# A change to a kernel

A Trainium2 kernel in Tile. Each change is traced through the code before it is run; then its result is given, and at the end why.

## The inputs

From the reference program:

~~~python
D_MODEL = 1024
BATCH = 1
SEQ = 1024
DEPTH = 1
PLE_DIM = 256
D_FF = 2816
HG_HEADS = 8
HG_DK = 128
HG_DV = 128
HG_WIDTH = HG_HEADS * HG_DK
HG_VWIDTH = HG_HEADS * HG_DV
CHUNK = 64
POOL_WINDOWS = (2, 4, 8, 16)
POOL_GROUPS = 4
POOL_CH = 128
POOL_WIDTH = POOL_GROUPS * POOL_CH
IN_SIZES = (HG_WIDTH, HG_WIDTH, HG_VWIDTH, HG_VWIDTH, POOL_WIDTH, D_MODEL, D_MODEL)
IN_COLS = HG_WIDTH * 2 + HG_VWIDTH * 2 + POOL_WIDTH + 2 * D_MODEL
EPS = 1e-6
kernel_name = "hybrid_hgrn2_pool_macaron_block"
_drawn_inputs = setup_inputs
def setup_inputs(seed: int = 0) -> dict:
    key = jax.random.key(seed)
    ks = jax.random.split(key, 26)
    L = DEPTH
    return {
        "x": jax.random.normal(ks[0], (BATCH, SEQ, D_MODEL), jnp.float32),
        "p": jax.random.normal(ks[1], (DEPTH, BATCH, SEQ, PLE_DIM), jnp.float32),
        "ffn1_norm": _gain(ks[2], (L, D_MODEL)),
        "ffn1_w1": _normal(ks[3], (L, D_MODEL, D_FF), D_MODEL),
        "ffn1_w3": _normal(ks[4], (L, D_MODEL, D_FF), D_MODEL),
        "ffn1_w2": _normal(ks[5], (L, D_FF, D_MODEL), D_FF),
        "mix_norm": _gain(ks[6], (L, D_MODEL)),
        "w_in": _normal(ks[7], (L, D_MODEL, IN_COLS), D_MODEL),
        "hgrn_lb": 0.1 * jax.random.normal(ks[8], (L + 1, HG_WIDTH), jnp.float32),
        "hgrn_onorm": _gain(ks[9], (L, HG_VWIDTH)),
        "w_branch_a": _normal(ks[10], (L, HG_VWIDTH, D_MODEL), HG_VWIDTH),
        "pool_w": _normal(ks[11], (L, POOL_GROUPS, POOL_CH, POOL_CH), POOL_CH),
        "pool_scale": _gain(ks[12], (L, POOL_WIDTH)),
        "w_branch_b": _normal(ks[13], (L, POOL_WIDTH, D_MODEL), POOL_WIDTH),
        "w_out": _normal(ks[14], (L, D_MODEL, D_MODEL), D_MODEL),
        "ffn2_norm": _gain(ks[15], (L, D_MODEL)),
        "ffn2_w1": _normal(ks[16], (L, D_MODEL, D_FF), D_MODEL),
        "ffn2_w3": _normal(ks[17], (L, D_MODEL, D_FF), D_MODEL),
        "ffn2_w2": _normal(ks[18], (L, D_FF, D_MODEL), D_FF),
        "ple_norm": _gain(ks[19], (L, D_MODEL)),
        "ple_w_gate": _normal(ks[20], (L, D_MODEL, D_MODEL), D_MODEL),
        "ple_w_proj": _normal(ks[21], (L, PLE_DIM, D_MODEL), PLE_DIM),
        "ple_post_norm": _gain(ks[22], (L, D_MODEL)),
        "final_norm": _gain(ks[23], (D_MODEL,)),
    }
def setup_inputs(seed=0):
    import zlib
    import numpy as np
    out = dict(_drawn_inputs(seed))
    spreads = {}
    factors = {'ffn1_norm': 6.679,
     'mix_norm': 4.826,
     'hgrn_lb': 8.0,
     'hgrn_onorm': 99.517,
     'pool_scale': 79.926,
     'ffn2_norm': 27.494,
     'ple_norm': 200.0,
     'ple_post_norm': 200.0,
     'final_norm': 24.628}
    for name, (base, spread) in spreads.items():
        noise = np.random.default_rng([zlib.crc32(name.encode()), seed]).standard_normal(out[name].shape)
        drawn = base * np.exp(spread * noise) if base else spread * noise
        out[name] = __import__('jax').numpy.asarray(drawn.astype(out[name].dtype))
    for name, factor in factors.items():
        out[name] = (out[name] * factor).astype(out[name].dtype)
    return out
~~~

## The kernel

This version passes the check below. Parts that the changes do not touch are left out, as marked.

~~~python
from contextlib import ExitStack
import concourse.bass as bass
import concourse.tile as tile
from concourse import mybir
from concourse._compat import with_exitstack
from concourse.masks import make_identity
F32 = mybir.dt.float32
F32R = mybir.dt.float32r
BF16 = mybir.dt.bfloat16
U32 = mybir.dt.uint32
U16 = mybir.dt.uint16
AF = mybir.ActivationFunctionType
ALU = mybir.AluOpType
P = 128
T = 1024
D = 1024
NT = T // P
KC = D // P
FC = 22
FP = FC // 2
HEADS = 8
NG = 4
HALF = 512
EPS = 1e-6
LEVELS = (1, 2, 4, 8, 16, 32, 64)
WARM = 11
ROOM = {"a": (1024, 28), "w": (1024, 12), "q": (1024, 4), "u": (512, 8), "h": (512, 5)}
BANKS = {"pA": 3, "pB": 1, "pC": 1, "aux": 3}
L, R = slice(0, HALF), slice(HALF, 2 * HALF)
@with_exitstack
def hybrid_block(ctx: ExitStack, tc: tile.TileContext, a: dict, out: bass.AP):
    nc = tc.nc
    const = ctx.enter_context(tc.tile_pool(name="const", bufs=1))
    sb = ctx.enter_context(tc.tile_pool(name="sb", bufs=1))
    psum = ctx.enter_context(tc.tile_pool(name="psum", bufs=1, space=bass.MemoryType.PSUM))
    dram = ctx.enter_context(tc.tile_pool(name="dram", bufs=1, space=bass.MemoryType.DRAM))
    n_names = [0]
    def name(s):
        n_names[0] += 1
        return f"{s}_{n_names[0]}"
    def t_(tag, s, dt=F32):
        n, bufs = ROOM[tag]
        return sb.tile([P, n], dt, tag=tag, name=name(s), bufs=bufs)
    def bank(tag, s=None):
        return psum.tile([P, HALF], F32, tag=tag, name=name(s or tag), bufs=BANKS[tag])
    def small(s, shape, dt=F32):
        return const.tile(list(shape), dt, tag=s, name=s, bufs=1)
    def in_dram(s, n=HALF):
        return dram.tile([P, n], F32, name=name(s))
    def add(o, x, y):
        nc.vector.tensor_tensor(o, x, y, ALU.add)
    def sub(o, x, y):
        nc.vector.tensor_tensor(o, x, y, ALU.subtract)
    def mul(o, x, y):
        nc.vector.tensor_tensor(o, x, y, ALU.mult)
    def pool_add(o, x, y):
        nc.gpsimd.tensor_tensor(o, x, y, ALU.add)
    def pool_sub(o, x, y):
        nc.gpsimd.tensor_tensor(o, x, y, ALU.subtract)
    ident = small("ident", [P, P])
# ... lines 61 to 77 left out
    def split(src, hi, lo):
        nc.scalar.copy(hi, src)
        nc.vector.tensor_tensor(lo, src, hi.bitcast(F32), ALU.subtract)
    def hilo(src, tag, s):
        n = src.shape[1]
        hi, lo = t_(tag, s + "h", F32R)[:, :n], t_(tag, s + "l", F32R)[:, :n]
        split(src, hi, lo)
        return hi, lo
    def hilo_half(src, tag, s):
        t = t_(tag, s, F32R)
        n = src.shape[1]
        hi, lo = t[:, :n], t[:, HALF : HALF + n]
        split(src, hi, lo)
        return hi, lo
    def halves(hl, m=HALF):
        n = hl[1].shape[1] // m
        return [(hl[0][:, c], hl[1][:, c]) for c in (slice(i * m, (i + 1) * m) for i in range(n))]
    def load(dst, src):
        nc.sync.dma_start(out=dst, in_=src)
        return dst
    def store(dst, src):
        nc.sync.dma_start(out=dst, in_=src)
    def mm3(ps, ah, al, bh, bl, first, last):
        kw = {"skip_group_check": True}
        nc.tensor.matmul(ps, ah, bh, start=first, stop=False, **kw)
        nc.tensor.matmul(ps, ah, bl, start=False, stop=False, **kw)
        nc.tensor.matmul(ps, al, bh, start=False, stop=last, **kw)
    def chunks(t, n=4):
        return [t[:, c * P : (c + 1) * P] for c in range(n)]
    stat_n = [0]
    def rstd(rs, ss, n):
        nc.vector.tensor_scalar(rs, ss, 1.0 / n, EPS, ALU.mult, ALU.add)
        nc.gpsimd.tensor_tensor(rs, rs, mhalf[:, : rs.shape[1]], ALU.pow)
    def stat(s, n=1):
        return const.tile([P, n], F32, tag=f"{s}{n}", name=name(s), bufs=4)
    def gain_rows(ap, tag="w"):
        return load(t_(tag, "gain"), ap.partition_broadcast(P))
    gains = small("gains", [P, 4, KC])
    load(gains, a["gains"])
    nc.vector.tensor_scalar(gains, gains, float(D) ** 0.5, None, ALU.mult)
    ngains = small("ngains", [P, 3, KC])
    nc.vector.tensor_scalar(ngains, gains[:, :3, :], -1.0, None, ALU.mult)
    NAMES = ("B11", "B21", "B22", "T1", "T2", "T3", "N4")
    def act_first(act, b11, b21):
        tile_ = t_("a", "x0h", F32R), t_("a", "x0l", F32R)
        for c, b in ((L, b11), (R, b21)):
            split(b, tile_[0][:, c], tile_[1][:, c])
        one, two = halves(tile_)
        act["B11"].append(one)
        act["B21"].append(two)
    def act_second(act, b11, b21, p12, b22, g, ng):
        t1, t3 = t_("w", "t1"), t_("w", "t3")
        nc.vector.scalar_tensor_tensor(t1[:, L], p12, g, b11, ALU.mult, ALU.subtract)
        nc.vector.scalar_tensor_tensor(t3[:, L], p12, ng, b22, ALU.mult, ALU.add)
        act["B22"].append(hilo_half(b22, "a", "x3"))
        sub(t1[:, R], b22, t1[:, L])
        sub(t3[:, R], b21, t1[:, R])
        for t, names in ((t1, ("T1", "T2")), (t3, ("T3", "N4"))):
            for n_, hl in zip(names, halves(hilo(t, "a", "x" + names[0]))):
                act[n_].append(hl)
    def new_act():
        return {n_: [] for n_ in NAMES}
    def normed_rows(x, ts):
        res = []
        for t in ts:
            xn = t_("a", "xn")
            ss, rs = stat("ss"), stat("rs")
            nc.scalar.activation(xn, x[t], AF.Square, accum_out=ss)
            nc.vector.tensor_scalar(rs, ss, D * EPS, None, ALU.add)
            nc.gpsimd.tensor_tensor(rs, rs, mhalf[:, :1], ALU.pow)
            nc.scalar.mul(xn, x[t], rs[:, 0:1])
            res.append(xn)
        return res
    def turned(xn, kc, tag="aux"):
        ps = bank(tag, "tr")
        for t in range(4):
            nc.tensor.transpose(ps[:, t * P : (t + 1) * P], xn[t][:, kc * P : (kc + 1) * P], ident)
        return ps
    def scales(x, ts):
        diag = t_("h", "diag")
        for i, t in enumerate(ts):
            ss, rs = stat("ss", 2), stat("rs")
            for k, c in ((1, R), (0, L)):
                sq = t_("h", "sq")
                nc.scalar.activation(sq, x[t][:, c], AF.Square, accum_out=ss[:, k : k + 1])
            nc.vector.tensor_scalar(rs, ss[:, 0:1], ss[:, 1:2], D * EPS, ALU.add, ALU.add)
            nc.gpsimd.tensor_tensor(rs, rs, mhalf[:, :1], ALU.pow)
            nc.vector.tensor_scalar(
                diag[:, i * P : (i + 1) * P], ident, rs[:, 0:1], None, ALU.mult
            )
        return diag
    def turned_by(x, ts, diag, kc, tag="aux"):
        ps = bank(tag, "tr")
        for i, t in enumerate(ts):
            c = slice(i * P, (i + 1) * P)
            nc.tensor.matmul(
                ps[:, c], x[t][:, kc * P : (kc + 1) * P], diag[:, c], start=True, stop=True
            )
        return ps
    def norm_act(x, which, tr="aux"):
        act = new_act()
        b1 = {}
        g = gains[:, which, :]
        ng = ngains[:, which, :]
        def first():
            xn = normed_rows(x, range(4))
            for kc in range(KC):
                ps = turned(xn, kc, tr)
                b1[kc] = t_(("u", "h")[kc >= 6], "b1")
                nc.scalar.mul(b1[kc], ps, g[:, kc : kc + 1])
                if kc % 2:
                    act_first(act, b1[kc - 1], b1[kc])
        def second():
            ts = range(4, 8)
            diag = scales(x, ts)
            yield
            for kc in range(0, KC, 2):
                p12 = turned_by(x, ts, diag, kc)
                b22 = t_("h", "b22")
                nc.scalar.mul(b22, turned_by(x, ts, diag, kc + 1), g[:, kc + 1 : kc + 2])
                act_second(
                    act, b1[kc], b1[kc + 1], p12, b22, g[:, kc : kc + 1], ng[:, kc : kc + 1]
                )
                yield
        return act, first, second
    SIDES = {
        1: ("A11", "B11"), 2: ("A12", "B21"), 3: ("S4", "B22"), 4: ("A22", "N4"),
        5: ("S1", "T1"), 6: ("S2", "T2"), 7: ("S3", "T3"),
    }
    waiting = []
    def flush():
        while waiting:
            waiting.pop(0)()
    def pair(wa, wb, act, tiles, on11, on22, on21, on12, early=False):
        c1, c2, c3 = tiles
        w = {}
        def product(i, ps, start):
            s, b = SIDES[i]
            hi, lo = w[s]
            for k in range(4):
                c = slice(k * P, (k + 1) * P)
                mm3(ps, hi[:, c], lo[:, c], *act[b][k], start and k == 0, k == 3)
        def raw(src, s):
            return load(t_("w", s), src)
        def sums(ra, rb):
            s = t_("w", "s1")
            pool_add(s[:, L], rb[:, L], rb[:, R])
            pool_sub(s[:, R], s[:, L], ra[:, L])
            w["S1"], w["S2"] = halves(hilo(s, "w", "ws"))
            w["A22"] = hilo_half(rb[:, R], "w", "wd")
            pool_sub(rb[:, L], ra[:, L], rb[:, L])
            pool_sub(rb[:, R], ra[:, R], s[:, R])
            w["S3"], w["S4"] = halves(hilo(rb, "w", "wt"))
        ra = raw(wa, "ra")
        if not early:
            rb = raw(wb, "rb")
        w["A11"], w["A12"] = halves(hilo(ra, "w", "wa"))
        if not early:
            sums(ra, rb)
        yield
        pa, pc = bank("pA"), bank("pC")
        product(1, pa, True)
        nc.scalar.copy(c1, pa)
        product(2, pc, True)
        add(c1, c1, pc)
        on11(c1)
        yield
        if early:
            sums(raw(wa, "ra"), raw(wb, "rb"))
        yield
        flush()
        pb = bank("pB")
        product(6, pa, False)
        nc.scalar.copy(c2, pa)
        product(5, pb, True)
        product(7, pa, False)
        nc.scalar.copy(c3, pa)
        add(c3, c3, pb)
        on22(c3)
        def rest():
            product(4, pa, False)
            on21(pa)
            product(3, pb, False)
            add(c2, c2, pb)
            on12(c2)
        waiting.append(rest)
    def steps(it, n=9):
        for _ in range(n):
            if next(it, 0) == 0:
                return
    LEADS = 3
    starts, leads = [], []
    def run_pair(*args, **kw):
        if not starts:
            steps(pair(*args, **kw))
            return
        second, n = starts[0], len(leads)
        it = pair(*args, **kw, early=True)
        leads.append(it)
        steps(it, 1 if n == 1 else 2)
        if n == 1:
            steps(leads[0], 1)
            steps(second, 2)
            steps(it, 1)
        if n < LEADS - 1:
            return
        steps(second)
        starts.clear()
        for i, it in enumerate(leads):
            steps(it, 2 if i else 1)
        leads.clear()
    TOK_TAGS = ("pA", "pA", "pA", "pB"), ("pC", "aux", "aux", "aux")
    def tok(order, lhs, rhs, read, between={}, first=()):
        banks = [None] * 4, [None] * 4
        todo = [(i, q) for q in range(2) for i in first]
        todo += [(i, None) for i in order if i not in first]
        for i, q in todo:
            if q is None:
                ls, rs = ([p for g in f(i, None) for p in g] for f in (lhs, rhs))
            else:
                ls, rs = lhs(i, q), rhs(i, q)
            line = int(i in (2, 5, 3))
            start = i in (1, 2, 5) and not q
            last = q in (None, 1)
            for j in range(4):
                if start:
                    banks[line][j] = bank(TOK_TAGS[line][j])
                ps = banks[line][j]
                c = slice(j * P, (j + 1) * P)
                for k, ((ah, al), (bh, bl)) in enumerate(zip(ls, rs)):
                    mm3(ps, ah[:, c], al[:, c], bh, bl, start and k == 0, last and k == len(ls) - 1)
                if last:
                    read(i, j, ps)
            if last and i in between:
                between[i]()
    def ffn_up(act, w1, w3, gs, after=None):
        chunk = []
        def one(c):
            g, c3 = t_("q", "g"), t_("u", "c3")
            g1, g2 = g[:, L], g[:, R]
            def silu(t):
                nc.scalar.activation(t, t, AF.Silu)
            def on12(t):
                silu(t)
                mul(g2, g2, c3)
                chunk.append((g1, g2))
                if len(chunk) == 2:
                    sums(c // 2)
            run_pair(
                w1[c], w3[c], act, (g1, g2, c3),
                silu, lambda t: None, lambda ps: mul(g1, g1, ps), on12,
            )
        def sums(p):
            (a11, a21), (a12, a22) = chunk
            chunk.clear()
            s1, s2, s3, s4 = (t_("h", f"gs{i}") for i in range(4))
            add(s1, a21, a22)
            sub(s2, s1, a11)
            sub(s3, a11, a21)
            sub(s4, a12, s2)
            for n_, t in (
                ("A11", a11), ("A12", a12), ("A22", a22),
                ("S1", s1), ("S2", s2), ("S3", s3), ("S4", s4),
            ):
                c = slice((p % 2) * HALF, (p % 2 + 1) * HALF)
                store(gs[n_][p // 2][:, c], t)
        for c in range(FC):
            one(c)
            if after and c in after:
                after[c]()
        flush()
    QUARTERS = ("B11", "B12", "B21", "B22")
    def weight_sums(w, to, q, c):
        b11, b12, b21, b22 = (
            load(t_("h", "q" + n_), w[q][i][:, c]) for i, n_ in enumerate(QUARTERS)
        )
        t1 = t_("h", "qT1")
        sub(t1, b12, b11)
        sub(b12, b22, b12)
        sub(b22, b22, t1)
        sub(b21, b21, b22)
        for n_, t in (("T1", t1), ("T2", b22), ("T3", b12), ("N4", b21)):
            store(to[n_][q][:, c], t)
    def sums_of(w, to, at):
        todo = [(q, c) for q in range(2) for c in (L, R)]
        return {c: (lambda t=t: weight_sums(w, to, *t)) for c, t in zip(at, todo)}
    def ffn_down(x_src, w2, gs, first=None):
        x = [None] * NT
        for group in ((0, 1), (2, 3), (4, 5)):
# ... lines 367 to 369 left out
            def raw(k, b):
                if b not in raws[k]:
                    c = slice(0, n[k] * HALF)
                    raws[k][b] = load(
                        t_("a", "r" + b)[:, c], w2[group[k]][QUARTERS.index(b)][:, c]
                    )
                return raws[k][b]
            def side(k, b):
# ... lines 378 to 391 left out
                return r[b]
            def parts(hls):
                return [halves(hl)[:m_] for hl, m_ in zip(hls, n)]
            def lhs(i, _):
                res = []
                for q, m in zip(group, n):
                    s = load(t_("a", "gr")[:, : m * HALF], gs[SIDES[i][0]][q][:, : m * HALF])
                    res.append(hilo(s, "a", "g"))
                return parts(res)
# ... lines 401 to 411 left out
            def read(i, j, ps):
                for t, d in {
                    1: ((j, L),), 2: ((j, L),), 6: ((j, R),), 5: ((4 + j, R),), 3: ((j, R),),
                    7: ((4 + j, R),), 4: ((4 + j, L),),
                }[i]:
                    xs = x[t][:, d]
                    nc.vector.scalar_tensor_tensor(xs, ps, 0.5, xs, ALU.mult, ALU.add)
# ... lines 419 to 439 left out
    def two_halves(s, n):
        return [[in_dram(f"{s}{i}_{half}") for half in range(2)] for i in range(n)]
    v_dram, og_dram, o_dram = (two_halves(s, HEADS) for s in ("v_dram", "og_dram", "o_dram"))
    ga_dram, gb_dram, yb_dram, y_dram = (
        two_halves(s, KC) for s in ("ga_dram", "gb_dram", "yb_dram", "y_dram")
    )
    m_dram = two_halves("m_dram", NG)
# ... lines 447 to 450 left out
    warm = sb.tile([P, HALF], BF16, tag="h", name="warm", bufs=ROOM["h"][1])
    nc.vector.memset(warm, 1.0)
    ps = bank("pA")
    for _ in range(WARM):
# ... lines 455 to 458 left out
    )
    def pw(j, i, tag):
        r = t_("w", "pw")
        load(r.rearrange("p (k n) -> p k n", k=2), pw_src[j][:, :, i * HALF : (i + 1) * HALF])
        return halves(hilo(r, tag, "pw"))
# ... lines 464 to 477 left out
    def norm_embed(d):
        c = (L, R)[d]
        gp = load(t_("u", "gp"), a["ple_post_norm"][c].partition_broadcast(P))
        for t in range(NT):
            e = load(t_("u", "e"), e_dram[t][:, c])
            nc.vector.scalar_tensor_tensor(
                e, e, e_rs[:, t : t + 1], gp, ALU.mult, ALU.mult
            )
            store(e_dram[t][:, c], e)
# ... lines 487 to 501 left out
    mix = {}
    def to_next(which, tr="aux"):
        def go(x):
            mix["act"], fst, mix["second"] = norm_act(x, which, tr)
            fst()
            for t in range(4):
                store(x_dram[t], x[t])
        return go
    def rest_of(x):
        def second():
            yield from mix["second"]()
            for t in range(4, NT):
                store(x_dram[t], x[t])
        starts.append(second())
        return mix["act"]
# ... lines 517 to 519 left out
    onorm = load(small("onorm", [P, HEADS]), a["hgrn_onorm"])
    pscale = load(small("pscale", [P, NG]), a["pool_scale"])
    w_in = a["w_in"]
# ... lines 523 to 525 left out
    Q, F, V, OG, PU, GA, GB = 0, 8, 16, 24, 32, 36, 44
    heads = {}
    def qf_pair(h):
        qk, f = [t_("q", "qk") for _ in range(2)], [t_("u", "f") for _ in range(2)]
        heads[h] = qk, f
        def q_(half):
            def go(q):
                k = qk[half][:, R]
                nc.scalar.activation(k, q, AF.Sigmoid)
                mul(q, q, k)
            return go
        def f_(half):
            def go(src):
                nc.scalar.activation(f[half], src, AF.Sigmoid)
                nc.vector.tensor_scalar(
                    f[half], f[half], lb1[:, h : h + 1], lb[:, h : h + 1], ALU.mult, ALU.add
                )
            return go
        run_pair(w_in[Q + h], w_in[F + h], act, (qk[0][:, L], qk[1][:, L], f[1]),
                 q_(0), f_(1), f_(0), q_(1))
    def out_pair(wa, wb, act_, done):
        c1, c2, c3, c4 = (t_("u", "o") for _ in range(4))
        run_pair(
            wa, wb, act_, (c1, c2, c3),
            lambda s: done(0, 0, c1, c1), lambda s: done(1, 1, c3, c3),
            lambda ps: done(1, 0, c4, ps), lambda s: done(0, 1, c2, c2),
        )
    def v_pair(h):
        def done(i, half, t, src):
            if src is not t:
                nc.scalar.copy(t, src)
            store(v_dram[h + i][half], t)
        out_pair(w_in[V + h], w_in[V + h + 1], act, done)
    def og_pair(h):
        def done(i, half, t, src):
            if src is not t:
                nc.scalar.activation(t, src, AF.Sigmoid)
                mul(t, t, src)
            else:
                s = t_("h", "sg")
                nc.scalar.activation(s, t, AF.Sigmoid)
                mul(t, t, s)
            store(og_dram[h + i][half], t)
        out_pair(w_in[OG + h], w_in[OG + h + 1], act, done)
    def gate_pair(at, j, dst):
        def done(i, half, t, src):
            nc.scalar.activation(t, src, AF.Sigmoid)
            store(dst[j + i][half], t)
        out_pair(w_in[at + j], w_in[at + j + 1], act, done)
    pw_split = []
    def pool_group(g, u):
        win = 2 << g
        cur, sh = u, 1
        while sh < win:
            nxt = [t_("h", "pw"), t_("h", "pw")]
            for half in range(2):
                c, n = cur[half], nxt[half]
                add(n[:, sh:], c[:, sh:], c[:, :-sh])
                if half == 0:
                    nc.vector.tensor_copy(n[:, :sh], c[:, :sh])
                else:
                    add(n[:, :sh], c[:, :sh], cur[0][:, HALF - sh :])
            cur = nxt
            sh *= 2
        mul(cur[0][:, :win], cur[0][:, :win], invc[:, :win])
        sub(u[0][:, :win], cur[0][:, :win], u[0][:, :win])
        for half in range(2):
            lo = 0 if half else win
            nc.vector.scalar_tensor_tensor(
                u[half][:, lo:], cur[half][:, lo:], 1.0 / win, u[half][:, lo:],
                ALU.mult, ALU.subtract,
            )
        if not pw_split:
            r = t_("h", "pwr")
            load(r.rearrange("p (g d) -> p g d", g=NG), a["pool_w"].rearrange("g c d -> c g d"))
            pw_split.append(hilo_half(r, "w", "pwhl"))
        wh, wl = pw_split[0]
        gc = slice(g * P, (g + 1) * P)
        for half in range(2):
            ph, pl = hilo_half(u[half], "w", "pb")
            ps = bank("aux")
            mm3(ps, wh[:, gc], wl[:, gc], ph, pl, True, True)
            nc.scalar.mul(u[half], ps, pscale[:, g : g + 1])
            store(m_dram[g][half], u[half])
    def pool_pair(g):
        got = {}
        def done(i, half, t, src):
            if src is not t:
                nc.scalar.copy(t, src)
            got[i, half] = t
            for k in range(2):
                if (k, 0) in got and (k, 1) in got:
                    pool_group(g + k, [got.pop((k, 0)), got.pop((k, 1))])
        out_pair(w_in[PU + g], w_in[PU + g + 1], act, done)
    states = {}
    def view(t, offset, dims):
        return bass.AP(t.tensor, t.offset + offset, [list(t.ap[0])] + dims)
    def hgrn(h, half):
        qk, f = heads[h][0][half], heads[h][1][half]
        q, k = qk[:, L], qk[:, R]
        qc, kc = chunks(q), chunks(k)
        state = states.get(h)
        sc = scores[half]
        nc.scalar.activation(k, f, AF.Copy, scale=-1.0, bias=1.0)
        v = load(t_("h", "v"), v_dram[h][half])
        og = load(t_("h", "og"), og_dram[h][half])
        ps = bank("aux")
        for p_, k_, q_ in zip(chunks(ps), kc, qc):
            nc.tensor.matmul(p_, k_, q_, start=True, stop=True)
        nc.vector.copy_predicated(
            sc, ident.bitcast(U32).unsqueeze(1).to_broadcast([P, 4, P]),
            ps.rearrange("p (c t) -> p c t", c=4),
        )
        ps = bank("aux")
        for p_, v_ in zip(chunks(ps), chunks(v)):
            nc.tensor.transpose(p_, v_, ident)
        nc.scalar.copy(v, ps)
        vc = chunks(v)
        tots = {1: f}
        tot = t_("h", "tot")
        at = 0
        for hh in LEVELS:
            n = HALF // (2 * hh)
            pv = tots[hh].rearrange("p (a two) -> p a two", two=2)
            tots[2 * hh] = tot[:, at : at + n]
            mul(tots[2 * hh], pv[:, :, 0], pv[:, :, 1])
            at += n
        mul(q, q, f)
        for hh in LEVELS:
            n = 64 // hh
            ps = bank("aux").rearrange("p (c x) -> p c x", c=4)
            m = 64 if hh == 64 else P
            for c in range(4):
                right = qc[c].rearrange("p (a two h) -> p a two h", two=2, h=hh)[:, :, 1, :]
                nc.tensor.matmul(ps[:m, c, :64], kc[c][:, :m], right, start=True, stop=True)
            if hh < 32:
                s4 = sc.rearrange("p c (a two h) -> p c a two h", two=2, h=hh)[:, :, :, 1, :]
                nc.vector.copy_predicated(
                    s4,
                    masks[hh].bitcast(U16).unsqueeze(1).unsqueeze(3).to_broadcast([P, 4, n, hh]),
                    ps[:, :, :64].rearrange("p c (a h) -> p c a h", h=hh),
                )
            else:
                for a_ in range(n):
                    rows = slice(2 * hh * a_, 2 * hh * a_ + hh)
                    nc.scalar.copy(
                        sc[rows, :, 2 * hh * a_ + hh : 2 * hh * (a_ + 1)],
                        ps[rows, :, hh * a_ : hh * (a_ + 1)],
                    )
            na = HALF // (2 * hh)
            both = view(qk, hh, [[HALF - hh, 2], [2 * hh, na], [1, hh]])
            by = view(tots[hh], 0, [[1, 2], [2, na], [0, hh]])
            mul(both, both, by)
        need = 4 - half
        ps = bank("aux")
        for p_, a_ in zip(chunks(ps)[:need], kc):
            nc.tensor.transpose(p_, a_, ident)
        nc.scalar.copy(k[:, : need * P], ps[:, : need * P])
        ps = bank("aux")
        for p_, a_, b_ in zip(chunks(ps)[:need], kc, vc):
            nc.tensor.matmul(p_, a_, b_, start=True, stop=True)
        befores = []
        for c, (s_, p_) in enumerate(zip(chunks(t_("h", "st")), chunks(ps))):
            befores.append(state)
            if c == need:
                break
            if state is None:
                nc.vector.tensor_copy(s_, p_)
            else:
                nc.vector.scalar_tensor_tensor(
                    s_, state, tots[128][:, c : c + 1], p_, ALU.mult, ALU.add
                )
            state = s_
        states[h] = state
        ps = bank("aux")
        for c, p_ in enumerate(chunks(ps)):
            s_ = befores[c]
            nc.tensor.matmul(p_, sc[:, c, :], vc[c], start=True, stop=s_ is None)
            if s_ is not None:
                nc.tensor.matmul(p_, qc[c], s_, start=False, stop=True)
        rs = const.tile([P, 4], F32, tag="rso", name=name("rso"), bufs=2)
        for c, (o_, p_) in enumerate(zip(qc, chunks(ps))):
            nc.scalar.activation(o_, p_, AF.Square, accum_out=rs[:, c : c + 1])
        rstd(rs, rs, P)
        nc.vector.tensor_tensor(
            q.rearrange("p (c t) -> p c t", c=4), ps.rearrange("p (c t) -> p c t", c=4),
            rs.unsqueeze(2).to_broadcast([P, 4, P]), ALU.mult,
        )
        ps = bank("aux")
        for p_, a_ in zip(chunks(ps), qc):
            nc.tensor.transpose(p_, a_, ident)
        nc.vector.scalar_tensor_tensor(og, ps, onorm[:, h : h + 1], og, ALU.mult, ALU.mult)
        store(o_dram[h][half], og)
    others = [
        lambda: gate_pair(GB, 0, gb_dram), lambda: pool_pair(0),
        lambda: gate_pair(GB, 2, gb_dram), lambda: pool_pair(2),
        lambda: gate_pair(GB, 4, gb_dram), lambda: gate_pair(GB, 6, gb_dram),
        lambda: gate_pair(GA, 0, ga_dram), lambda: gate_pair(GA, 2, ga_dram),
        lambda: gate_pair(GA, 4, ga_dram), lambda: gate_pair(GA, 6, ga_dram),
    ]
    qf_pair(0)
    for h in range(HEADS):
        if h < HEADS - 1:
            qf_pair(h + 1)
        if h % 2 == 0:
            v_pair(h)
            og_pair(h)
            flush()
        for half in range(2):
            hgrn(h, half)
        others.pop(0)()
        if h in (1, 3):
            others.pop(0)()
    m_parts = []
    for g in range(NG):
        m = t_("q", "m")
        for half, c in enumerate((L, R)):
            load(m[:, c], m_dram[g][half])
        m_parts.append(halves(hilo(m, "a", "m")))
    BANKS_B = ("aux", "aux", "pA", "aux", "pA")
    n_b = [0]
    def branch_b(j):
        r = load(t_("w", "rw")[:, :HALF], a["w_branch_b"][j])
        wh, wl = hilo_half(r, "w", "wb")
        for half, cols in enumerate((L, R)):
            gb = load(t_("h", "gb"), gb_dram[j][half])
            ps = bank(BANKS_B[n_b[0] % len(BANKS_B)], "yb")
            n_b[0] += 1
            for i, g in enumerate((0, 2, 1, 3)):
                c = slice(i * P, (i + 1) * P)
                mm3(ps, wh[:, c], wl[:, c], *m_parts[g][half], i == 0, i == 3)
            t = t_("u", "o")
            mul(t, ps, gb)
            store(yb_dram[j][half], t)
    act_a = new_act()
    def load_act(i):
        b1, b2 = t_("q", "b1"), t_("q", "b2")
        for b, half in ((b1, 0), (b2, 1)):
            for c, at in ((L, 2 * i), (R, 2 * i + 1)):
                load(b[:, c], o_dram[at][half])
        b11, b21, b12, b22 = b1[:, L], b1[:, R], b2[:, L], b2[:, R]
        def put(names, hl):
            for n_, p in zip(names, halves(hl)):
                act_a[n_].append(p)
        put(("B11", "B21"), hilo(b1, "a", "x0"))
        act_a["B22"].append(hilo_half(b22, "a", "x3"))
        sub(b11, b12, b11)
        sub(b12, b22, b12)
        sub(b22, b22, b11)
        sub(b21, b21, b22)
        put(("T1", "N4"), hilo(b1, "a", "xT1"))
        put(("T3", "T2"), hilo(b2, "a", "xT3"))
    for j in range(KC):
        branch_b(j)
        if j % 2:
            load_act(j // 2)
    for j in range(0, KC, 2):
        def done(i, half, t, src, j=j):
            ga = load(t_("h", "ga"), ga_dram[j + i][half])
            yb = load(t_("h", "yb"), yb_dram[j + i][half])
            mul(t, src, ga)
            add(t, t, yb)
            store(y_dram[j + i][half], t)
        out_pair(a["w_branch_a"][j], a["w_branch_a"][j + 1], act_a, done)
    flush()
    def tok_sides(act_of, w, ws):
        f32 = {}
        def side(n_, q):
            if (n_, q) in f32:
                return f32[n_, q]
            if n_ in ("A11", "A12", "A21", "A22"):
                t = act_of(n_, q)
            elif n_ == "S3":
                t = side("A11", q)
                sub(t, t, side("A21", q))
            elif n_ == "S1":
                side("S3", q)
                t = side("A21", q)
                add(t, t, side("A22", q))
            elif n_ == "S2":
                t = t_("w", "s2")
                sub(t, side("A22", q), side("S3", q))
            elif n_ == "S4":
                t = side("A12", q)
                sub(t, t, side("S2", q))
            f32[n_, q] = t
            return t
        def lhs(i, q):
            n_ = SIDES[i][0]
            if q is not None:
                return halves(hilo(side(n_, q), "a", "y"))
            res = [halves(hilo(side(n_, q), "a", "y")) for q in range(2)]
            if n_ == "S2":
                for q in range(2):
                    side("S4", q)
            return res
        def weight(n_, q):
            src = w[q][QUARTERS.index(n_)] if n_ in QUARTERS else ws[n_][q]
            return halves(hilo(load(t_("a", "r" + n_), src), "w", "wo"))
        def rhs(i, q):
            n_ = SIDES[i][1]
            return weight(n_, q) if q is not None else [weight(n_, q) for q in range(2)]
        return lhs, rhs
    PLACES = {"A11": (0, 0), "A21": (0, 1), "A12": (1, 0), "A22": (1, 1)}
    def y_of(n_, q):
        odd, half = PLACES[n_]
        t = t_("a", "y")
        for i, c in enumerate((L, R)):
            load(t[:, c], y_dram[4 * q + 2 * i + odd][half])
        return t
    x = [None] * NT
    def read(i, j, ps):
        for t, d in {
            1: ((j, L),), 2: ((j, L),), 6: ((j, R),), 5: ((4 + j, R),), 3: ((j, R),),
            7: ((4 + j, R),), 4: ((4 + j, L),),
        }[i]:
            if x[t] is None:
                x[t] = load(t_("q" if t < 4 else "a", "x"), x_dram[t])
            add(x[t][:, d], ps, x[t][:, d])
    tok((1, 2, 5, 6, 3, 7, 4), *tok_sides(y_of, a["w_out"], wo_dram), read,
        {3: lambda: to_next(2)(x)}, first=(1, 2))
    act = rest_of(x)
    ffn_up(act, a["ffn2_w1"], a["ffn2_w3"], gs_dram,
           sums_of(a["ple_w_gate"], wg_dram, (6, 8, 10, 12)))
    rows = {}
    def turned_rows(x, half):
        ts = range(4 * half, 4 * half + 4)
        xn = scales(x, ts) if half else normed_rows(x, ts)
        names = ("A21", "A22") if half else ("A11", "A12")
        for q in range(2):
            for n_ in names:
                rows[n_, q] = t_("a", "b")
            for i, c in enumerate((L, R)):
                for odd, n_ in enumerate(names):
                    kc = 4 * q + 2 * i + odd
                    ps = turned_by(x, ts, xn, kc) if half else turned(xn, kc)
                    nc.scalar.mul(rows[n_, q][:, c], ps, gains[:, 3, kc : kc + 1])
    x = ffn_down(x_dram, a["ffn2_w2"], gs_dram, lambda x: turned_rows(x, 0))
    turned_rows(x, 1)
    gf = gain_rows(a["final_norm"], "a")
# ... lines 866 to 887 left out
    def read(i, j, ps):
        if i in (1, 6, 5):
            kept[i, j] = t_("u", "g")
            nc.scalar.copy(kept[i, j], ps)
        elif i == 4:
            gate(4 + j, 0, ps, t_("u", "g"))
        else:
            at, t, d = {2: (1, j, 0), 3: (6, j, 1), 7: (5, 4 + j, 1)}[i]
            g = kept.pop((at, j))
            add(g, g, ps)
            gate(t, d, g, g)
# ... lines 899 to 902 left out
    def cols(w):
        k, c = w.shape
        w = w.reshape(k // (2 * P), 2, P, c // P, P)
        return w.transpose(3, 2, 1, 0, 4).reshape(c // P, P, k)
    def quarters(w):
        k = w.shape[0]
        w = w.reshape(k // (4 * P), 2, 2, P, 2, HALF)
        return w.transpose(0, 2, 4, 3, 1, 5).reshape(k // (4 * P), 4, P, 2 * HALF)
    def w2(w):
        w = np.concatenate([w, w[: 2 * P]]).reshape(6 * 4 * P, D)
        return quarters(w)
# ... lines 914 to 936 left out
def kernel(**inputs):
# ... lines 938 to 942 left out
    aps = {
        k: nc.dram_tensor(
# ... lines 945 to 948 left out
    out = nc.dram_tensor("out_0_dram", (T, D), mybir.dt.from_np(np.dtype("float32")), kind="ExternalOutput").ap()
# ... lines 950 to 954 left out
~~~

## The check

Each version is built for the chip and then run in the instruction-level simulator with its race detector on. The run must end, and the outputs must be finite and agree with the reference within bounds. A version can fail by a data race, a semaphore race, a deadlock, NaN or inf, wrong values, a read of memory that it has not written, or a refusal by the build. The simulator fills memory that was never written with NaN and refuses most reads of bytes that still belong to an earlier tile. Tile gives a tile its slot at its first write; tiles of one tag take their slots in the order in which the code first writes them, while other ready work may be reordered; a deadlock over slots is found when the kernel is built.

## Change 1, to the kernel above

~~~diff
--- before.py
+++ after.py
@@ -190,7 +190,7 @@
         def second():
             ts = range(4, 8)
             diag = scales(x, ts)
-            yield
+            yield True
             for kc in range(0, KC, 2):
                 p12 = turned_by(x, ts, diag, kc)
                 b22 = t_("h", "b22")
@@ -198,16 +198,19 @@
                 act_second(
                     act, b1[kc], b1[kc + 1], p12, b22, g[:, kc : kc + 1], ng[:, kc : kc + 1]
                 )
-                yield
+                yield True
         return act, first, second
     SIDES = {
         1: ("A11", "B11"), 2: ("A12", "B21"), 3: ("S4", "B22"), 4: ("A22", "N4"),
         5: ("S1", "T1"), 6: ("S2", "T2"), 7: ("S3", "T3"),
     }
     waiting = []
+    def flushed():
+        while waiting:
+            yield from waiting.pop(0)()
     def flush():
-        while waiting:
-            waiting.pop(0)()
+        for _ in flushed():
+            pass
     def pair(wa, wb, act, tiles, on11, on22, on21, on12, early=False):
         c1, c2, c3 = tiles
         w = {}
@@ -217,6 +220,7 @@
             for k in range(4):
                 c = slice(k * P, (k + 1) * P)
                 mm3(ps, hi[:, c], lo[:, c], *act[b][k], start and k == 0, k == 3)
+                yield False
         def raw(src, s):
             return load(t_("w", s), src)
         def sums(ra, rb):
@@ -234,42 +238,43 @@
         w["A11"], w["A12"] = halves(hilo(ra, "w", "wa"))
         if not early:
             sums(ra, rb)
-        yield
+        yield True
         pa, pc = bank("pA"), bank("pC")
-        product(1, pa, True)
+        yield from product(1, pa, True)
         nc.scalar.copy(c1, pa)
-        product(2, pc, True)
+        yield from product(2, pc, True)
         add(c1, c1, pc)
         on11(c1)
-        yield
+        yield True
         if early:
             sums(raw(wa, "ra"), raw(wb, "rb"))
-        yield
-        flush()
+        yield True
+        yield from flushed()
         pb = bank("pB")
-        product(6, pa, False)
+        yield from product(6, pa, False)
         nc.scalar.copy(c2, pa)
-        product(5, pb, True)
-        product(7, pa, False)
+        yield from product(5, pb, True)
+        yield from product(7, pa, False)
         nc.scalar.copy(c3, pa)
         add(c3, c3, pb)
         on22(c3)
         def rest():
-            product(4, pa, False)
+            yield from product(4, pa, False)
             on21(pa)
-            product(3, pb, False)
+            yield from product(3, pb, False)
             add(c2, c2, pb)
             on12(c2)
         waiting.append(rest)
     def steps(it, n=9):
-        for _ in range(n):
-            if next(it, 0) == 0:
+        for end in it:
+            n -= end
+            if not n:
                 return
     LEADS = 3
     starts, leads = [], []
     def run_pair(*args, **kw):
         if not starts:
-            steps(pair(*args, **kw))
+            yield from pair(*args, **kw)
             return
         second, n = starts[0], len(leads)
         it = pair(*args, **kw, early=True)
@@ -323,10 +328,10 @@
                 chunk.append((g1, g2))
                 if len(chunk) == 2:
                     sums(c // 2)
-            run_pair(
+            steps(run_pair(
                 w1[c], w3[c], act, (g1, g2, c3),
                 silu, lambda t: None, lambda ps: mul(g1, g1, ps), on12,
-            )
+            ))
         def sums(p):
             (a11, a21), (a12, a22) = chunk
             chunk.clear()
@@ -541,11 +546,11 @@
                     f[half], f[half], lb1[:, h : h + 1], lb[:, h : h + 1], ALU.mult, ALU.add
                 )
             return go
-        run_pair(w_in[Q + h], w_in[F + h], act, (qk[0][:, L], qk[1][:, L], f[1]),
+        yield from run_pair(w_in[Q + h], w_in[F + h], act, (qk[0][:, L], qk[1][:, L], f[1]),
                  q_(0), f_(1), f_(0), q_(1))
     def out_pair(wa, wb, act_, done):
         c1, c2, c3, c4 = (t_("u", "o") for _ in range(4))
-        run_pair(
+        yield from run_pair(
             wa, wb, act_, (c1, c2, c3),
             lambda s: done(0, 0, c1, c1), lambda s: done(1, 1, c3, c3),
             lambda ps: done(1, 0, c4, ps), lambda s: done(0, 1, c2, c2),
@@ -555,7 +560,8 @@
             if src is not t:
                 nc.scalar.copy(t, src)
             store(v_dram[h + i][half], t)
-        out_pair(w_in[V + h], w_in[V + h + 1], act, done)
+        yield from out_pair(w_in[V + h], w_in[V + h + 1], act, done)
+    og_there = set()
     def og_pair(h):
         def done(i, half, t, src):
             if src is not t:
@@ -566,18 +572,20 @@
                 nc.scalar.activation(s, t, AF.Sigmoid)
                 mul(t, t, s)
             store(og_dram[h + i][half], t)
-        out_pair(w_in[OG + h], w_in[OG + h + 1], act, done)
+            og_there.add((h + i, half))
+        yield from out_pair(w_in[OG + h], w_in[OG + h + 1], act, done)
     def gate_pair(at, j, dst):
         def done(i, half, t, src):
             nc.scalar.activation(t, src, AF.Sigmoid)
             store(dst[j + i][half], t)
-        out_pair(w_in[at + j], w_in[at + j + 1], act, done)
-    pw_split = []
-    def pool_group(g, u):
+        yield from out_pair(w_in[at + j], w_in[at + j + 1], act, done)
+    pooled = []
+    def pool_means(g, u):
         win = 2 << g
         cur, sh = u, 1
         while sh < win:
-            nxt = [t_("h", "pw"), t_("h", "pw")]
+            both = t_("w", "pw")
+            nxt = [both[:, L], both[:, R]]
             for half in range(2):
                 c, n = cur[half], nxt[half]
                 add(n[:, sh:], c[:, sh:], c[:, :-sh])
@@ -595,18 +603,21 @@
                 u[half][:, lo:], cur[half][:, lo:], 1.0 / win, u[half][:, lo:],
                 ALU.mult, ALU.subtract,
             )
-        if not pw_split:
-            r = t_("h", "pwr")
-            load(r.rearrange("p (g d) -> p g d", g=NG), a["pool_w"].rearrange("g c d -> c g d"))
-            pw_split.append(hilo_half(r, "w", "pwhl"))
-        wh, wl = pw_split[0]
-        gc = slice(g * P, (g + 1) * P)
-        for half in range(2):
-            ph, pl = hilo_half(u[half], "w", "pb")
-            ps = bank("aux")
-            mm3(ps, wh[:, gc], wl[:, gc], ph, pl, True, True)
-            nc.scalar.mul(u[half], ps, pscale[:, g : g + 1])
-            store(m_dram[g][half], u[half])
+        pooled.append((g, u))
+    def pool_maps():
+        r = t_("h", "pwr")
+        load(r.rearrange("p (g d) -> p g d", g=NG), a["pool_w"].rearrange("g c d -> c g d"))
+        wh, wl = hilo_half(r, "w", "pwhl")
+        while pooled:
+            g, u = pooled.pop(0)
+            gc = slice(g * P, (g + 1) * P)
+            for half in range(2):
+                ph, pl = hilo_half(u[half], "w", "pb")
+                ps = bank("aux")
+                mm3(ps, wh[:, gc], wl[:, gc], ph, pl, True, True)
+                nc.scalar.mul(u[half], ps, pscale[:, g : g + 1])
+                store(m_dram[g][half], u[half])
+                yield False
     def pool_pair(g):
         got = {}
         def done(i, half, t, src):
@@ -615,8 +626,8 @@
             got[i, half] = t
             for k in range(2):
                 if (k, 0) in got and (k, 1) in got:
-                    pool_group(g + k, [got.pop((k, 0)), got.pop((k, 1))])
-        out_pair(w_in[PU + g], w_in[PU + g + 1], act, done)
+                    pool_means(g + k, [got.pop((k, 0)), got.pop((k, 1))])
+        yield from out_pair(w_in[PU + g], w_in[PU + g + 1], act, done)
     states = {}
     def view(t, offset, dims):
         return bass.AP(t.tensor, t.offset + offset, [list(t.ap[0])] + dims)
@@ -628,10 +639,10 @@
         sc = scores[half]
         nc.scalar.activation(k, f, AF.Copy, scale=-1.0, bias=1.0)
         v = load(t_("h", "v"), v_dram[h][half])
-        og = load(t_("h", "og"), og_dram[h][half])
         ps = bank("aux")
         for p_, k_, q_ in zip(chunks(ps), kc, qc):
             nc.tensor.matmul(p_, k_, q_, start=True, stop=True)
+        yield
         nc.vector.copy_predicated(
             sc, ident.bitcast(U32).unsqueeze(1).to_broadcast([P, 4, P]),
             ps.rearrange("p (c t) -> p c t", c=4),
@@ -639,6 +650,7 @@
         ps = bank("aux")
         for p_, v_ in zip(chunks(ps), chunks(v)):
             nc.tensor.transpose(p_, v_, ident)
+        yield
         nc.scalar.copy(v, ps)
         vc = chunks(v)
         tots = {1: f}
@@ -658,6 +670,7 @@
             for c in range(4):
                 right = qc[c].rearrange("p (a two h) -> p a two h", two=2, h=hh)[:, :, 1, :]
                 nc.tensor.matmul(ps[:m, c, :64], kc[c][:, :m], right, start=True, stop=True)
+            yield
             if hh < 32:
                 s4 = sc.rearrange("p c (a two h) -> p c a two h", two=2, h=hh)[:, :, :, 1, :]
                 nc.vector.copy_predicated(
@@ -680,10 +693,14 @@
         ps = bank("aux")
         for p_, a_ in zip(chunks(ps)[:need], kc):
             nc.tensor.transpose(p_, a_, ident)
+        yield
         nc.scalar.copy(k[:, : need * P], ps[:, : need * P])
         ps = bank("aux")
         for p_, a_, b_ in zip(chunks(ps)[:need], kc, vc):
             nc.tensor.matmul(p_, a_, b_, start=True, stop=True)
+        yield
+        assert (h, half) in og_there
+        og = load(t_("h", "og"), og_dram[h][half])
         befores = []
         for c, (s_, p_) in enumerate(zip(chunks(t_("h", "st")), chunks(ps))):
             befores.append(state)
@@ -703,6 +720,7 @@
             nc.tensor.matmul(p_, sc[:, c, :], vc[c], start=True, stop=s_ is None)
             if s_ is not None:
                 nc.tensor.matmul(p_, qc[c], s_, start=False, stop=True)
+        yield
         rs = const.tile([P, 4], F32, tag="rso", name=name("rso"), bufs=2)
         for c, (o_, p_) in enumerate(zip(qc, chunks(ps))):
             nc.scalar.activation(o_, p_, AF.Square, accum_out=rs[:, c : c + 1])
@@ -711,52 +729,67 @@
             q.rearrange("p (c t) -> p c t", c=4), ps.rearrange("p (c t) -> p c t", c=4),
             rs.unsqueeze(2).to_broadcast([P, 4, P]), ALU.mult,
         )
-        ps = bank("aux")
-        for p_, a_ in zip(chunks(ps), qc):
-            nc.tensor.transpose(p_, a_, ident)
-        nc.vector.scalar_tensor_tensor(og, ps, onorm[:, h : h + 1], og, ALU.mult, ALU.mult)
-        store(o_dram[h][half], og)
-    others = [
-        lambda: gate_pair(GB, 0, gb_dram), lambda: pool_pair(0),
-        lambda: gate_pair(GB, 2, gb_dram), lambda: pool_pair(2),
-        lambda: gate_pair(GB, 4, gb_dram), lambda: gate_pair(GB, 6, gb_dram),
-        lambda: gate_pair(GA, 0, ga_dram), lambda: gate_pair(GA, 2, ga_dram),
-        lambda: gate_pair(GA, 4, ga_dram), lambda: gate_pair(GA, 6, ga_dram),
-    ]
-    qf_pair(0)
-    for h in range(HEADS):
-        if h < HEADS - 1:
-            qf_pair(h + 1)
-        if h % 2 == 0:
-            v_pair(h)
-            og_pair(h)
-            flush()
+        def turn():
+            ps = bank("aux")
+            for p_, a_ in zip(chunks(ps), qc):
+                nc.tensor.transpose(p_, a_, ident)
+            nc.vector.scalar_tensor_tensor(og, ps, onorm[:, h : h + 1], og, ALU.mult, ALU.mult)
+            store(o_dram[h][half], og)
+        turns.append(turn)
+    GROUPS = 2 * 13
+    turns = []
+    def head(h):
         for half in range(2):
-            hgrn(h, half)
-        others.pop(0)()
-        if h in (1, 3):
-            others.pop(0)()
+            for i, _ in enumerate(hgrn(h, half)):
+                if i == 2 and turns:
+                    turns.pop(0)()
+                yield
+    def among(its, groups, n):
+        parts = (p for it in its for p in it if not p)
+        done = 0
+        for i, _ in enumerate(groups, 1):
+            while done * GROUPS < i * n:
+                next(parts, None)
+                done += 1
+        for _ in parts:
+            pass
+    PAIR = 28
+    more = {
+        0: lambda: (pool_pair(0), qf_pair(1), pool_maps(), gate_pair(GB, 0, gb_dram)),
+        2: lambda: (pool_pair(2), qf_pair(3), pool_maps(), gate_pair(GB, 2, gb_dram)),
+        4: lambda: (qf_pair(5), gate_pair(GB, 4, gb_dram), gate_pair(GB, 6, gb_dram)),
+        6: lambda: (qf_pair(7), gate_pair(GA, 0, ga_dram), gate_pair(GA, 2, ga_dram)),
+        7: lambda: (gate_pair(GA, 4, ga_dram), gate_pair(GA, 6, ga_dram), flushed(), act_b(),
+                    branch_b(0)),
+    }
+    for it in (qf_pair(0), v_pair(0), og_pair(0)):
+        steps(it)
     m_parts = []
-    for g in range(NG):
-        m = t_("q", "m")
-        for half, c in enumerate((L, R)):
-            load(m[:, c], m_dram[g][half])
-        m_parts.append(halves(hilo(m, "a", "m")))
-    BANKS_B = ("aux", "aux", "pA", "aux", "pA")
-    n_b = [0]
+    def act_b():
+        for g in range(NG):
+            m = t_("q", "m")
+            for half, c in enumerate((L, R)):
+                load(m[:, c], m_dram[g][half])
+            m_parts.append(halves(hilo(m, "a", "m")))
+        yield True
     def branch_b(j):
         r = load(t_("w", "rw")[:, :HALF], a["w_branch_b"][j])
         wh, wl = hilo_half(r, "w", "wb")
         for half, cols in enumerate((L, R)):
             gb = load(t_("h", "gb"), gb_dram[j][half])
-            ps = bank(BANKS_B[n_b[0] % len(BANKS_B)], "yb")
-            n_b[0] += 1
+            ps = bank("pA", "yb")
             for i, g in enumerate((0, 2, 1, 3)):
                 c = slice(i * P, (i + 1) * P)
                 mm3(ps, wh[:, c], wl[:, c], *m_parts[g][half], i == 0, i == 3)
+                yield False
             t = t_("u", "o")
             mul(t, ps, gb)
             store(yb_dram[j][half], t)
+    with tc.manual_schedule(engines={nc.tensor.engine}):
+        for h in range(HEADS):
+            its = more[h]() if h in more else (qf_pair(h + 1), v_pair(h + 1), og_pair(h + 1))
+            among(its, head(h), (74 if h == 7 else 3 * PAIR + 4 * (h in (0, 2))))
+        turns.pop(0)()
     act_a = new_act()
     def load_act(i):
         b1, b2 = t_("q", "b1"), t_("q", "b2")
@@ -775,8 +808,8 @@
         sub(b21, b21, b22)
         put(("T1", "N4"), hilo(b1, "a", "xT1"))
         put(("T3", "T2"), hilo(b2, "a", "xT3"))
-    for j in range(KC):
-        branch_b(j)
+    for j in range(1, KC):
+        steps(branch_b(j))
         if j % 2:
             load_act(j // 2)
     for j in range(0, KC, 2):
@@ -786,7 +819,7 @@
             mul(t, src, ga)
             add(t, t, yb)
             store(y_dram[j + i][half], t)
-        out_pair(a["w_branch_a"][j], a["w_branch_a"][j + 1], act_a, done)
+        steps(out_pair(a["w_branch_a"][j], a["w_branch_a"][j + 1], act_a, done))
     flush()
     def tok_sides(act_of, w, ws):
         f32 = {}
~~~

### Trace

1. The diff, hunk by hunk.
 - `second`: bare `yield` becomes `yield True`.
 - `flushed`/`flush`: `rest` becomes a generator. `product` yields False after each `mm3`. `pair` uses `yield from` (banks pA, pB, pC).
 - `steps`: counts only True. `run_pair`, `qf_pair`, `out_pair` and their callers become generators; `ffn_up` wraps its call in `steps`.
 - `og_pair`: records `og_there`.
 - `pool_means`: scratch moves from tag h to tag w (one 1024-wide tile cut into L and R). `pool_maps`: holds the matmuls, with tags h, w and aux.
 - `hgrn`: yields after each matmul group, loads `og` later, and defers its last transpose to `turn`.
 - `head`, `among`, `more`: interleave pairs with heads under `tc.manual_schedule(engines={nc.tensor.engine})`.
 - `act_b`, `branch_b`: become generators; `branch_b(0)` moves into head 7 and uses bank pA only.
 - Tail: `range(1, KC)` with `steps`.

2. Does `steps` still stop where it did? `n -= end` subtracts 1 for True and 0 for False. `pair` gives True three times and `second` five times, both under 9. `steps(it, 1)` stops at the first True, as `next` did. The generators are kept in `leads` and `starts`, so leaving the `for` does not close them. `branch_b` under `steps` never lowers n and runs to its end. Closed.

3. Are the leads safe in their new order qf(0), v(0), og(0)? Tag u has 8 slots. Six `b1` tiles may be live, plus c1 of v and c1 of og: 8. Tag h holds `b1` for kc 6 and 7, `diag`, and now `sg`: 4 of 5. pA holds three banks for three leads. Closed by the counts.

4. Does each reader come after its writer? v(0)'s `rest` runs in og(0)'s `flushed`. og(0)'s `rest` runs in parts 9 to 16 of head 0, ahead of half 1, whose `assert (h, half) in og_there` needs (0,1). At odd h, v(h+1) is flushed inside og(h+1). qf(1) is flushed by `gate_pair(GB, 0, gb_dram)`. `pool_pair`'s `rest` runs inside the following qf pair, so `pooled` has two entries before `pool_maps`. `m_dram` is filled in heads 0 and 2 and read in head 7. The DRAM tiles come from a pool, so Tile carries these dependencies.

5. Tag q has 4 slots. At odd h, after two groups `among` has run 7 parts (2·84/26 = 6.46, rounded up). qk[h+1][0] is written on part 5. Live then: qk[h-1][1] (its turn is pending), qk[h] twice, and the new one: 4. qk[h+1][1] comes on part 21, after the turn at i == 2. It fits exactly.

6. Tag u in head 0: f(0) 2, pool tiles 4, f[1] of qf(1): 7 of 8. f[0] comes in the gate's flush, after `pool_maps`. Tag w at `pool_means`: ws 2, wd 1, wt 2 of the qf pair, wt 2 of the pool pair, two `pw`: 9 of 12. Aux: one `hgrn` bank across a yield plus one for `turn` or `pool_maps`: 2 of 3. pA: two pairs. pB is opened only after the flush. These close.

7. Tag a is full with `act` (7 tiles × 4 = 28). `act_b` writes 8 more, but stands behind `flushed()` in head 7's tuple, so the last reads of `act` precede it in code.

8. Tag h has `"h": (512, 5)`. In half 1, when `st` is first written, the live tiles are:
 - st of half 0 (read as `state`),
 - `v` (read through `vc`),
 - `tot` (it holds `tots[128]`),
 - `og`,
 - the new `st`.
That is all 5. Any tile held by the interleaved work across that point is one too many. `sg` and `pwr` are created and finished between yields. `gb` in `branch_b` is different: it is loaded before four `mm3` calls with `yield False` between them, and read only after them, in `mul(t, ps, gb)`. Can `gb` be live there?

9. Counting head 7's parts: `gate_pair(GA, 4)` gives 8 + 8 (flush of the previous rest) + 12 = 28. `gate_pair(GA, 6)` gives 28. `flushed()` gives 8. Total 64. `act_b` yields True, which is filtered. `branch_b(0)` has parts 65 to 72.

 Counting `hgrn`'s yields: scores 1, v transpose 1, levels 7, k transpose 1, k·v matmul 1, outputs 1: 12 per half, 24 in all. `GROUPS` is 26 because `turn` is the thirteenth matmul group of a half and has no yield of its own; the final `for _ in parts` takes what remains.

10. Running `while done * GROUPS < i * n` with n = 74:
 - i = 1: 74, done = 3.
 - i = 12: 888, done = 35.
 - i = 22: 1628, done = 63 (63·26 = 1638).
 - i = 23: 1702; 64·26 = 1664 and 65·26 = 1690 are both less; done = 66.
 - i = 24: 1776, done = 69.
 i = 23 is half 1's eleventh yield, just before `og = load(t_("h", "og"), og_dram[h][half])`. Part 65 starts `branch_b(0)` and loads `gb`; part 66 issues its second `mm3`. The head then resumes.

11. Tag h then holds st(7,0), `v`, `tot`, `gb`: 4. `og` takes the fifth. The first `scalar_tensor_tensor` into `st` needs a sixth slot. What can release one?
 - st(7,0): that same instruction reads it as `state`, so it stays.
 - `tot`: the same instruction reads `tots[128]`.
 - `v`: the output matmuls for c = 1 to 3 also read the new `st`.
 - `og`: freed after the last `turn`, later still.
 - `gb`: freed after `mul`, which needs the third and fourth `mm3`.

12. Could those two `mm3` calls run early and free `gb`? Their operands do not depend on the head. They stand in code behind `matmul(p_, sc[:, c, :], vc[c], ...)` and `matmul(p_, qc[c], s_, ...)`, because the next parts come only after yield 24. `manual_schedule` names the tensor engine, and the interleaving suggests that that engine keeps the code's order. The Trainium skill's TensorE page has MATMULs start and complete in program order, with only LDWEIGHTS pulled ahead. So `mm3` three waits for the output matmuls, they wait for `st`, `st` waits for a slot, and `gb` waits for `mm3` three. The cycle is closed.

13. Remaining places: the tail's `range(1, KC)` follows `branch_b(0)` correctly, `load_act` still runs at odd j, and the last `turns.pop(0)()` stores o_dram for (7,1) before `load_act`. These are sound, but are not reached.

14. The fault to be met first is the sixth live h tile in head 7, half 1, a deadlock over slots that the build should find. It follows from the counts on any schedule that keeps PE in code order. The only reservation is the unseen meaning of `manual_schedule`. No data race or wrong value was found ahead of it.

Verdict before the run: it deadlocks (chance of passing: 7 in 100).

### Result

The version deadlocked.

~~~text
DeadlockException: Deadlock detected!
Tile st_1920_11016 (needed by I-11017, InstTensorScalarPtr from kernel.py::712) is waiting for a slot of tag 'h' of pool 'sb' (bufs=5); all of that tag's slots are held by gb_1917_11005, og_1919_11014, st_1885_10745, tot_1891_10809, v_1888_10777.
Tile s1_2028_11471 (needed by I-11472, InstTensorTensor from kernel.py::57) is waiting for a slot of tag 'w' of pool 'sb' (bufs=12); all of that tag's slots are held by ra_2024_11463, rb_2025_11465, wah_2026_11467, wal_2027_11468, wb_1916_11002, wb_1929_11074, wb_1946_11140, wb_1954_11181, wb_1971_11247, wb_1979_11288, wb_1996_11354, wb_2004_11395.
Tile xT3l_1994_11349 (needed by I-11351, InstTensorTensor from kernel.py::80) is waiting for a slot of tag 'a' of pool 'sb' (bufs=28); all of that tag's slots are held by mh_1904_10975, mh_1907_10982, mh_1910_10989, mh_1913_10996, ml_1905_10976, ml_1908_10983, ml_1911_10990, ml_1914_10997, x0h_1938_11119, x0h_1963_11226, x0h_1988_11333, x0l_1939_11120, x0l_1964_11227, x0l_1989_11334, x3_1940_11123, x3_1965_11230, x3_1990_11337, xT1h_1941_11130, xT1h_1966_11237, xT1h_1991_11344, xT1l_1942_11131, xT1l_1967_11238, xT1l_1992_11345, xT3h_1943_11134, xT3h_1968_11241, xT3h_1993_11348, xT3l_1944_11135 [cut]
Tile x_2146_12156 (needed by I-12157, InstDMACopy from kernel.py::96) is waiting for a slot of tag 'q' of pool 'sb' (bufs=4); all of that tag's slots are held by b1_2011_11434, b2_1987_11328, b2_2012_11435, qk_1752_9871.
If the tiles on a line above must be live at the same time, raise bufs= for their tag or give some of them another tag.
  line 983, in kernel: with tile.TileContext(nc) as tc:
~~~

## Trying a fix

Steps 8 to 12 found this: `gb_1917_11005` joins `og_1919_11014`, `st_1885_10745`, `tot_1891_10809` and `v_1888_10777`, so `st_1920_11016` lacks a sixth `h` slot. The repair must start part 65 only after yield 24; rate 72 does so, since 23·72 = 1656 is covered by 64·26 = 1664.

~~~diff
--- before.py
+++ after.py
@@ -789,5 +789,5 @@
         for h in range(HEADS):
             its = more[h]() if h in more else (qf_pair(h + 1), v_pair(h + 1), og_pair(h + 1))
-            among(its, head(h), (74 if h == 7 else 3 * PAIR + 4 * (h in (0, 2))))
+            among(its, head(h), (72 if h == 7 else 3 * PAIR + 4 * (h in (0, 2))))
         turns.pop(0)()
     act_a = new_act()
~~~

At i = 23 exactly 64 parts have run; `gb` first appears at i = 24, behind the output matmuls in code, so `v` can release its slot to it. The new `st` then makes five `h` tiles. The message's `w`, `a` and `q` lines look like consequences of the stuck `branch_b(0)`. All 72 parts still run. A hidden race or late slot shortage in the tail remains possible, but less likely than a pass. Chance of passing: 85 in 100.

The patched version passed the check.

The run confirms that rate 72 removes the deadlock; it was not run on a chip. The patch cures the fault for the check. It moves the first two `mm3` of `branch_b(0)` from between yields 23 and 24 of head 7 to after yield 24.

The try's "must start part 65 only after yield 24" is too strong: by count, `gb` in tag `u` would fit too. The other waiting tags were consequences, as forecast.

## Why change 1 failed

A slot may not wait on a matmul that code order puts behind a matmul which itself waits for that slot: here the output matmuls that read the new `st`. The rule comes from `tc.manual_schedule(engines={nc.tensor.engine})`. The message does not state it, but `gb` among the holders bears it out, since its remaining `mm3` calls need nothing from the head. In the first kernel `branch_b` ran after all heads, so each `st` had its slot before the first `gb`.

On a chip. The build stops while the instructions are being ordered, so no program exists and nothing reaches a chip.

The trace in hindsight. Right, and by the real cause. Steps 8 to 12 decided it, and the passing run at rate 72 fits the count of steps 9 and 10.

Step 11 is false in one line: "the output matmuls for c = 1 to 3 also read the new `st`". The matmuls reading `vc[c]` read no `st`; only `nc.tensor.matmul(p_, qc[c], s_, ...)` does. `v` stays because the reads of `vc[2]` and `vc[3]` stand behind that matmul for c = 1.

Step 12 guessed what `manual_schedule` does, and leaned on a hardware ordering rule for a question of the builder. No second fault was named, and the patched version showed none.

To carry over. When generators interleave two streams on an engine kept in code order, count per tag the tiles each stream holds across every yield. Then check that no slot can be freed only by an instruction of that engine placed after another of its instructions that waits for the slot.
